# A change to a kernel

A Trainium2 kernel in Tile for eight cores. Each change is traced through the code before it is run; then its result is given, and at the end why.

## The inputs

From the reference program:

~~~python
D_MODEL = 1024
BATCH = 1
SEQ = 2048
DEPTH = 1
CHUNK = 64
Q_BLOCK = 128
N_MEM = 256
EPS = 1e-6
FOX_HEADS = 8
FOX_HEAD_DIM = 64
FOX_WIDTH = FOX_HEADS * FOX_HEAD_DIM
GDN_HEADS = 4
GDN_HEAD_DIM = 128
GDN_WIDTH = GDN_HEADS * GDN_HEAD_DIM
CONV_K = 4
MEM_HEADS = 4
MEM_HEAD_DIM = 128
MEM_WIDTH = MEM_HEADS * MEM_HEAD_DIM
N_BRANCH = 3
BRANCH_WIDTH = 512
IN_SIZES = (FOX_WIDTH, FOX_WIDTH, FOX_WIDTH, FOX_HEADS, FOX_WIDTH,
            GDN_WIDTH, GDN_WIDTH, GDN_WIDTH, GDN_HEADS, GDN_HEADS, GDN_WIDTH,
            MEM_WIDTH, MEM_WIDTH,
            N_BRANCH * D_MODEL)
N_IN = sum(IN_SIZES)
kernel_name = 'hybrid_fox_gdn_memory_gated_merge'
_drawn_inputs = setup_float32
def setup_float32(seed: int = 0) -> dict:
    key = jax.random.key(0)
    ks = jax.random.split(key, 16)
    f32 = jnp.float32
    x = jax.random.normal(ks[0], (BATCH, SEQ, D_MODEL), f32)
    mem = jax.random.normal(ks[1], (BATCH, N_MEM, D_MODEL), f32)
    norm_g = 1.0 + 0.02 * jax.random.normal(ks[2], (DEPTH, D_MODEL), f32)
    w_in = jax.random.normal(ks[3], (DEPTH, D_MODEL, N_IN), f32) * (D_MODEL ** -0.5)
    b_fg = 1.0 + 3.0 * jax.random.uniform(ks[4], (DEPTH, FOX_HEADS), f32)
    b_merge = 0.02 * jax.random.normal(ks[5], (DEPTH, N_BRANCH * D_MODEL), f32)
    conv_w = jax.random.normal(ks[6], (DEPTH, CONV_K, 3 * GDN_WIDTH), f32) * (CONV_K ** -0.5)
    a_log = jnp.log(jax.random.uniform(ks[7], (DEPTH, GDN_HEADS), f32, 1.0, 16.0))
    dt0 = jnp.exp(jax.random.uniform(ks[8], (DEPTH, GDN_HEADS), f32,
                                     float(np.log(1e-3)), float(np.log(1e-1))))
    dt_bias = dt0 + jnp.log(-jnp.expm1(-dt0))
    gdn_norm_g = 1.0 + 0.02 * jax.random.normal(ks[9], (DEPTH, GDN_HEAD_DIM), f32)
    mem_norm_g = 1.0 + 0.02 * jax.random.normal(ks[10], (DEPTH, D_MODEL), f32)
    w_mem_kv = jax.random.normal(ks[11], (DEPTH, D_MODEL, 2 * MEM_WIDTH), f32) * (D_MODEL ** -0.5)
    w_branch = jax.random.normal(ks[12], (DEPTH, N_BRANCH, BRANCH_WIDTH, D_MODEL), f32) * (BRANCH_WIDTH ** -0.5)
    w_out = jax.random.normal(ks[13], (DEPTH, D_MODEL, D_MODEL), f32) * (0.5 * D_MODEL ** -0.5)
    final_norm_g = 1.0 + 0.02 * jax.random.normal(ks[14], (D_MODEL,), f32)
    return {'x': x, 'mem': mem, 'norm_g': norm_g, 'w_in': w_in, 'b_fg': b_fg,
            'b_merge': b_merge, 'conv_w': conv_w, 'a_log': a_log, 'dt_bias': dt_bias,
            'gdn_norm_g': gdn_norm_g, 'mem_norm_g': mem_norm_g, 'w_mem_kv': w_mem_kv,
            'w_branch': w_branch, 'w_out': w_out, 'final_norm_g': final_norm_g}
def setup_float32(seed=0):
    import zlib
    import numpy as np
    out = dict(_drawn_inputs(seed))
    spreads = {}
    factors = {'mem': 3.612,
     'norm_g': 8.0,
     'b_merge': 21.69,
     'gdn_norm_g': 64.0,
     'mem_norm_g': 8.0,
     'w_mem_kv': 3.419,
     'final_norm_g': 8.257}
    for name, (base, spread) in spreads.items():
        noise = np.random.default_rng([zlib.crc32(name.encode()), seed]).standard_normal(out[name].shape)
        drawn = base * np.exp(spread * noise) if base else spread * noise
        out[name] = __import__('jax').numpy.asarray(drawn.astype(out[name].dtype))
    for name, factor in factors.items():
        out[name] = (out[name] * factor).astype(out[name].dtype)
    return out
def setup_inputs():
    return {k: jnp.asarray(v).astype(jnp.bfloat16) for k, v in setup_float32(0).items()}
~~~

## The kernel

This version passes the check below. Parts that the changes do not touch are left out, as marked.

~~~python
import numpy as np
import concourse.bass as bass
import concourse.tile as tile
from concourse import mybir
BF = mybir.dt.bfloat16
F32 = mybir.dt.float32
ACT = mybir.ActivationFunctionType
ALU = mybir.AluOpType
AX = mybir.AxisListType
P = 128
AXES = ("core_a", "core_b", "hbm")
EPS = 1e-6
NEG = -1.0e30
# ... lines 14 to 18 left out
def _const_tables():
    i = np.arange(P)
    r, c = i[:, None], i[None, :]
    ident = (r == c).astype(np.float32)
    triu = (r <= c).astype(np.float32)
    strict = (r < c).astype(np.float32)
# ... lines 25 to 30 left out
    m_q = np.where(c > r, NEG, 0.0)
    m_k = np.where(r > c, NEG, 0.0)
    tabs = [ident, triu, strict, nbd_up, nbd_lo] + offs + [m_q, m_k, np.ones((P, P))]
    return np.concatenate(tabs, axis=1).astype(np.float32)
def kernel(tc, ins, outs):
    nc = tc.nc
    dbg = outs[1] if len(outs) > 1 else None
    pe, act, dve, pool_e, sp = nc.tensor, nc.scalar, nc.vector, nc.gpsimd, nc.sync
    pid = nc.partition_id()
    half = pid % 2
    hd = pid // 2
    from contextlib import ExitStack
    with ExitStack() as es:
        cst = es.enter_context(tc.sbuf_pool(name="cst", bufs=1))
        big = es.enter_context(tc.sbuf_pool(name="big", bufs=1))
        wrk = es.enter_context(tc.sbuf_pool(name="wrk", bufs=2))
        pp = es.enter_context(tc.psum_pool(name="pp", bufs=1))
        PB = {"g": 3, "f": 2, "o": 1, "m": 2}
        def ps(st="m"):
            return pp.tile([P, 512], F32, name="ps_" + st, tag="ps_" + st, bufs=PB[st])
        def psb(st="m"):
            return pp.tile([P, 1024], BF, name="psb_" + st, tag="ps_" + st, bufs=PB[st])
        x_in = ins["x"].rearrange("o s d -> (o s) d")
        w_in = ins["w_in"].rearrange("o d n -> (o d) n").rearrange("(k p) n -> p k n", p=P)
        ev = [big.tile([P, 8, 1024], BF, name=f"ev{j}", tag="t16", bufs=2) for j in range(2)]
        sg = cst.tile([P, 8, 32], F32, name="sg")
# ... lines 57 to 62 stand in the diff
        act.dma_start(out=gbc[:], in_=ins["norm_g"][0:1, :].to_broadcast([P, 1024]))
        sp.dma_start(out=xo[:, 1, :], in_=x_in[P:2 * P, :])
# ... lines 65 to 97 stand in the diff
            act.activation(out=junk[:], in_=src, func=ACT.Square, accum_out=ss[:])
            rs = wrk.tile([P, 1], F32, name="rs")
            dve.tensor_scalar(out=rs[:], in0=ss[:], scalar1=1.0 / 1024, scalar2=eps, op0=ALU.mult, op1=ALU.add)
            pool_e.tensor_tensor(out=rs[:], in0=rs[:], in1=mhalf[:, 0:rs.shape[-1]], op=ALU.pow)
            dve.scalar_tensor_tensor(out=dst, in0=src, scalar=rs[:], in1=gb, op0=ALU.mult, op1=ALU.mult)
        GRP = [list(range(8))]
        def bcast(dst, src, **kw):
            with tc.collective(replica_groups=GRP, shared_outs=[dst], sems=1) as cc:
                inc = cc.remote_dma_broadcast_einops(dst, src, remote_sem=cc.sems[0], **kw)
                cc.wait_inc(cc.sems[0], inc, acquire=[dst])
                return cc.triggers[-1]
        hTo = big.tile([P, 2, 8, P], BF, name="hTo")
        for j in range(2):
            hn = wrk.tile([P, 1024], BF, name="hn", tag="b1", bufs=2)
            rms_rows(hn[:], xo[:, j, :], gbc[:], EPS)
            pt = psb()
            for k in range(8):
                pe.transpose(pt[:, k * P:(k + 1) * P], hn[:, k * P:(k + 1) * P], ident)
            if j == 0:
# ... lines 117 to 123 stand in the diff
        ctb = cst.tile([P, NT - P], BF, name="ctb")
        behind(ctb[0:1, 0:1])
        pool_e.dma_start(out=ctb[:], in_=ct_d[:, P:])
        def ctx(i):
            return ctb[:, (i - 1) * P:i * P]
# ... lines 129 to 134 stand in the diff
        behind(wfm[0:1, 0, 0, 0:1])
        for n, (o1, o2) in enumerate(((O_AQ, O_AK), (O_AV, O_AZ))):
            sp.dma_start(out=wf[:, :, n, 0:64], in_=w_in[:, :, bass.ds(pid * 64 + o1, 64)])
            sp.dma_start(out=wf[:, :, n, 64:128], in_=w_in[:, :, bass.ds(pid * 64 + o2, 64)])
# ... lines 139 to 151 stand in the diff
        sm = cst.tile([P, 2, 16], F32, name="sm")
        pl = ps()
        for j in range(2):
            for k in range(8):
                pe.matmul(pl[:, j * 16:j * 16 + 16], lhsT=hTo[:, j, k, :], rhs=w16[:, k, :], start=k == 0, stop=k == 7)
        plv = pl[:, 0:32].rearrange("p (j c) -> p j c", j=2)
        u = cst.tile([P, 2, 16], F32, name="u")
        dve.tensor_tensor(out=u[:, :, 0:8], in0=plv[:, :, 0:8], in1=bfg[:].unsqueeze(1).to_broadcast([P, 2, 8]), op=ALU.add)
# ... lines 160 to 176 left out
        cols = cst.tile([P, 37], F32, name="cols")
# ... lines 178 to 181 left out
        dve.tensor_scalar(out=g05[:], in0=cols[:, 36:37], scalar1=0.5, scalar2=None, op0=ALU.mult)
        def evv(j):
            return ev[j][:].rearrange("p r (k t) -> p r k t", k=8)
        def own(j, k):
            return evv(j)[:, bass.ds(half * 4, 4), k, :]
        def silu2(dst, src, shape):
            th = wrk.tile([P, 512], BF, name="th", tag="th", bufs=2)
            t = th[0:shape[0], 0:shape[1]]
# ... lines 190 to 231 stand in the diff
        gcol = cst.tile([P, 8], F32, name="gcol")
        dve.tensor_copy(gcol[:].unsqueeze(2), sgt[:, bass.ds(half * 8, 8), bass.ds(hd + 8, 1)])
        bcol = cst.tile([P, 8], F32, name="bcol")
        dve.tensor_copy(bcol[:].unsqueeze(2), sgt[:, bass.ds(half * 8, 8), bass.ds(hd + 12, 1)])
        pg = ps("g")
        pe.matmul(pg[:, 0:8], lhsT=triu_f[:], rhs=gcol[:], start=True, stop=True)
# ... lines 238 to 264 stand in the diff
        act.activation(out=eg[:], in_=Gc[:], func=ACT.Exp)
        ed = cst.tile([P, 8], F32, name="ed")
        dve.tensor_tensor(out=ed[:], in0=Gl[:], in1=Gc[:], op=ALU.subtract)
        act.activation(out=ed[:], in_=ed[:], func=ACT.Exp)
        dve.tensor_tensor(out=ed[:], in0=ed[:], in1=bcol[:], op=ALU.mult)
        def sumsq_tok(y, out_col):
            sq = wrk.tile([P, 1024], BF, name="sq", tag="b1g", bufs=2)
            dve.tensor_tensor(out=sq[:], in0=y[:], in1=y[:], op=ALU.mult)
            pz = ps("g")
            for c in range(8):
                pe.matmul(pz[:, c:c + 1], lhsT=sq[:, c * P:(c + 1) * P], rhs=ones_b[:, 0:1], start=True, stop=True)
            dve.tensor_scalar(out=out_col[:], in0=pz[:, 0:8], scalar1=4 * EPS, scalar2=None, op0=ALU.add)
            pool_e.tensor_tensor(out=out_col[:], in0=out_col[:], in1=mhalf[:, 0:out_col.shape[-1]], op=ALU.pow)
        rk = cst.tile([P, 8], F32, name="rk")
        sumsq_tok(yk, rk)
        rq = cst.tile([P, 8], F32, name="rq")
# ... lines 281 to 287 stand in the diff
        dve.tensor_tensor(out=kn[:], in0=pk[:].rearrange("p (c d) -> p c d", d=P), in1=rk[:].unsqueeze(2).to_broadcast([P, 8, P]), op=ALU.mult)
        kv = big.tile([P, 8, 2, P], BF, name="kv", tag="t4g", bufs=2)
        pv_ = psb("g")
# ... lines 291 to 309 stand in the diff
            for c4 in range(4):
                c = b * 4 + c4
                pe.matmul(pa[:, c4 * P:(c4 + 1) * P], lhsT=knT[:, c, :], rhs=knT[:, c, :], start=True, stop=True)
                pe.matmul(pb2[:, c4 * P:(c4 + 1) * P], lhsT=knT[:, c, :], rhs=yq[:, c * P:(c + 1) * P], start=True, stop=True)
            for c4 in range(4):
                c = b * 4 + c4
                dve.scalar_tensor_tensor(out=Lm[:, c, :], in0=pa[:, c4 * P:(c4 + 1) * P], scalar=bcol[:, c:c + 1], in1=gam_s[:, c, :], op0=ALU.mult, op1=ALU.mult)
# ... lines 317 to 323 stand in the diff
                return wrk.tile([P, 4, P], BF, name=nm, tag="inv", bufs=9)
            def mm4(lhs, rhs):
                pm = ps("g")
                for c4 in range(4):
                    pe.matmul(pm[:, c4 * P:(c4 + 1) * P], lhsT=lhs[:, c4, :], rhs=rhs[:, c4, :], start=True, stop=True)
                return pm[:].rearrange("p (c t) -> p c t", t=P)
# ... lines 330 to 341 left out
            X = new("X0")
            dve.tensor_tensor(out=X[:], in0=Pm[:], in1=bc4(ident), op=ALU.add)
            for lv in range(3):
# ... lines 345 to 356 left out
                X = Xn
            xtp = tr4(X)
            XT = new("XT")
            act.copy(XT[:], xtp)
            for lv in range(3):
# ... lines 362 to 369 left out
                else:
                    put = mm4(Y, XT)
                    Xn = new(f"U{lv}")
                    dve.tensor_tensor(out=Xn[:], in0=pu, in1=X[:], op=ALU.add)
                    XTn = new(f"UT{lv}")
                    dve.tensor_tensor(out=XTn[:], in0=put, in1=XT[:], op=ALU.add)
                    X, XT = Xn, XTn
        wu = big.tile([P, 8, 2, P], BF, name="wu", tag="t6", bufs=1)
        for c2 in range(4):
            pw = ps("g")
# ... lines 380 to 387 stand in the diff
                c = b * 4 + c4
                pe.matmul(pm[:, c4 * P:(c4 + 1) * P], lhsT=wu[:, c, 0, :], rhs=dkd[:, c, :], start=True, stop=True)
            act.mul(nPT[:, b * 4:b * 4 + 4, :].rearrange("p c d -> p (c d)"), pm[:], -1.0)
            pt = psb("g")
            for c4 in range(4):
                c = b * 4 + c4
                pe.transpose(pt[:, c4 * P:(c4 + 1) * P], wu[:, c, 0, :], ident)
            act.mul(nwT[:, b * 4:b * 4 + 4, :].rearrange("p c d -> p (c d)"), pt[:, 0:512], -1.0)
        def chain(S_f, S_b, keep, last):
            for c in range(8 if last else 7):
# ... lines 398 to 403 left out
                nf = wrk.tile([P, P], F32, name="S_f")
                if has:
                    dve.scalar_tensor_tensor(out=nb, in0=S_f[:], scalar=egl[:, c:c + 1], in1=pc[:, 0:P], op0=ALU.mult, op1=ALU.add)
                    dve.scalar_tensor_tensor(out=nf[:], in0=S_f[:], scalar=egl[:, c:c + 1], in1=pc[:, 0:P], op0=ALU.mult, op1=ALU.add)
                else:
                    dve.tensor_copy(nb, pc[:, 0:P])
# ... lines 410 to 447 stand in the diff
        yb0 = ybs[:, 0].rearrange("p r t -> p (r t)")
        dve.scalar_tensor_tensor(out=yb0, in0=pot[:], scalar=g05[:], in1=szb[:], op0=ALU.mult, op1=ALU.mult)
# ... lines 450 to 455 stand in the diff
            m32 = wrk.tile([P, 1024], F32, name="m32", tag="acc", bufs=1)
            rms_rows(m32[:], memt[:, j, :], mgbc[:], EPS)
            mn = wrk.tile([P, 1024], BF, name="mn", tag="b1", bufs=2)
            act.copy(mn[:], m32[:])
            ml = wrk.tile([P, 1024], BF, name="ml", tag="b1", bufs=2)
            dve.tensor_tensor(out=ml[:], in0=m32[:], in1=mn[:], op=ALU.subtract)
            for src, dst in ((mn, memT), (ml, memL)):
# ... lines 463 to 482 left out
        for n in range(2):
            for j in range(2):
                pq = ps()
                for k in range(8):
                    pe.matmul(pq[:], lhsT=wm[:, k, n, :], rhs=own(j, k), start=k == 0, stop=k == 7)
                pv = pq[:].rearrange("p (r t) -> p r t", t=P)
# ... lines 489 to 491 left out
                else:
                    th = wrk.tile([P, 512], BF, name="th", tag="th", bufs=2)
# ... lines 494 to 520 left out
        for q in range(2):
            pom = ps()
            for m in range(2):
                pe.matmul(pom[:], lhsT=mv[:, m, :], rhs=pTm[:, m, q * 512:(q + 1) * 512], start=m == 0, stop=m == 1)
            dst = yms[:, 0].rearrange("p r t -> p (r t)")[:, q * 512:(q + 1) * 512]
            dve.scalar_tensor_tensor(out=dst, in0=pom[:], scalar=0.5, in1=szm[:, q * 512:(q + 1) * 512], op0=ALU.mult, op1=ALU.mult)
# ... lines 527 to 650 stand in the diff
            if n == 0:
                behind(wgt[0:1, 0, 0:1])
            sp.dma_start(out=wgt[:], in_=w_in[:, :, O_G + n * 512:O_G + (n + 1) * 512])
            for m in range(4):
                pgt = ps()
                for k in range(8):
                    pe.matmul(pgt[:, 0:256], lhsT=wgt[:, k, m * P:(m + 1) * P], rhs=hTo[:, :, k, :], start=k == 0, stop=k == 7)
# ... lines 658 to 660 left out
        sp.dma_start(out=wbA[:], in_=wb_d[:, 4:12, :])
        wbB = big.tile([P, 4, 1024], BF, name="wbB", tag="w8", bufs=3)
        sp.dma_start(out=wbB[:], in_=wb_d[:, 0:4, :])
        wo = big.tile([P, 8, 1024], BF, name="wo", tag="t16", bufs=2)
        wo_d = ins["w_out"].rearrange("o d e -> (o d) e").rearrange("(k p) d -> p k d", p=P)
        sp.dma_start(out=wo[:], in_=wo_d)
        fgb = big.tile([P, 1024], BF, name="fgb", tag="t2m", bufs=4)
        sp.dma_start(out=fgb[:], in_=ins["final_norm_g"].rearrange("(o d) -> o d", o=1).to_broadcast([P, 1024]))
# ... lines 669 to 684 left out
                pr_ = wrk.tile([P, 512], F32, name=f"prod{n}", tag="f512", bufs=2)
# ... lines 686 to 690 left out
        sp.dma_start(out=xo2[:], in_=x_in.rearrange("(j p) d -> p j d", p=P))
# ... lines 692 to 707 left out
~~~

## The check

Each version is built for the chip and then run in the instruction-level simulator with its race detector on. The run must end, and the outputs must be finite and agree with the reference within bounds. A version can fail by a data race, a semaphore race, a deadlock, NaN or inf, wrong values, a read of memory that it has not written, or a refusal by the build. The simulator fills memory that was never written with NaN and refuses most reads of bytes that still belong to an earlier tile. Tile gives a tile its slot at its first write; tiles of one tag take their slots in the order in which the code first writes them, while other ready work may be reordered; a deadlock over slots is found when the kernel is built.

## Change 1, to the kernel above

~~~diff
--- before.py
+++ after.py
@@ -57,6 +57,9 @@
         ctab = _const_tables()
         ct_d = nc.inline_tensor(ctab, name="ctab")
         NT = ctab.shape[1]
+        warm = cst.tile([P, 1], F32, name="warm")
+        dve.memset(warm[:], 0.0)
+        act.activation(out=warm[:], in_=warm[:], func=ACT.Tanh)
         xo = big.tile([P, 2, 1024], BF, name="xo", tag="t4m", bufs=3)
         sp.dma_start(out=xo[:, 0, :], in_=x_in[0:P, :])
         gbc = big.tile([P, 1024], BF, name="gbc", tag="t2m", bufs=4)
@@ -65,33 +68,33 @@
         idt = cst.tile([P, P], BF, name="idt")
         pool_e.dma_start(out=idt[:], in_=ct_d[:, 0:P])
         ident = idt[:]
-        triu_f = cst.tile([P, P], F32, name="triu_f")
-        act.dma_start(out=triu_f[:], in_=ct_d[:, P:2 * P])
         ones_f = cst.tile([P, P], F32, name="ones_f")
         dve.memset(ones_f[:], 1.0)
         mhalf = cst.tile([P, 16], F32, name="mhalf")
         dve.memset(mhalf[:], -0.5)
-        fl_d = nc.inline_tensor(np.array([[k % 2] * P for k in range(8)], dtype=np.float32), name="fltab")
-        flag = cst.tile([P, 1], F32, name="flag")
-        act.dma_start(out=flag[:], in_=fl_d[bass.ds(pid, 1), :].rearrange("a p -> p a"))
         w16 = cst.tile([P, 8, 16], BF, name="w16")
         sp.dma_start(out=w16[:, :, 0:8], in_=w_in[:, :, O_AF:O_AF + 8])
         sp.dma_start(out=w16[:, :, 8:16], in_=w_in[:, :, O_BA:O_BA + 8])
         bfg = cst.tile([P, 8], BF, name="bfg")
-        act.dma_start(out=bfg[:], in_=ins["b_fg"][0:1, :].to_broadcast([P, 8]))
+        sp.dma_start(out=bfg[:], in_=ins["b_fg"][0:1, :].to_broadcast([P, 8]))
         alo = cst.tile([P, 4], BF, name="alo")
-        act.dma_start(out=alo[:], in_=ins["a_log"][0:1, :].to_broadcast([P, 4]))
+        sp.dma_start(out=alo[:], in_=ins["a_log"][0:1, :].to_broadcast([P, 4]))
         dtb = cst.tile([P, 4], BF, name="dtb")
-        act.dma_start(out=dtb[:], in_=ins["dt_bias"][0:1, :].to_broadcast([P, 4]))
-        rows = cst.tile([37, P], BF, name="rows")
-        act.dma_start(out=rows[0:24, :], in_=ins["b_merge"].rearrange("o (n p) -> (o n) p", p=P))
-        for n in range(3):
-            act.dma_start(out=rows[24 + 4 * n:28 + 4 * n, :],
-                          in_=ins["conv_w"].rearrange("o k c -> (o k) c")[:, bass.ds(hd * P + 512 * n, P)])
-        act.dma_start(out=rows[36:37, :], in_=ins["gdn_norm_g"][0:1, :])
+        sp.dma_start(out=dtb[:], in_=ins["dt_bias"][0:1, :].to_broadcast([P, 4]))
         wg4 = big.tile([P, 8, 4, P], BF, name="wg4", tag="w8", bufs=3)
         for n, o in ((1, O_BK), (2, O_BV), (0, O_BQ), (3, O_BZ)):
             sp.dma_start(out=wg4[:, :, n, :], in_=w_in[:, :, bass.ds(hd * P + o, P)])
+        rows = cst.tile([37, P], BF, name="rows")
+        sp.dma_start(out=rows[0:24, :], in_=ins["b_merge"].rearrange("o (n p) -> (o n) p", p=P))
+        for n in range(3):
+            sp.dma_start(out=rows[24 + 4 * n:28 + 4 * n, :],
+                         in_=ins["conv_w"].rearrange("o k c -> (o k) c")[:, bass.ds(hd * P + 512 * n, P)])
+        sp.dma_start(out=rows[36:37, :], in_=ins["gdn_norm_g"][0:1, :])
+        triu_f = cst.tile([P, P], F32, name="triu_f")
+        sp.dma_start(out=triu_f[:], in_=ct_d[:, P:2 * P])
+        fl_d = nc.inline_tensor(np.array([[k % 2] * P for k in range(8)], dtype=np.float32), name="fltab")
+        flag = cst.tile([P, 1], F32, name="flag")
+        sp.dma_start(out=flag[:], in_=fl_d[bass.ds(pid, 1), :].rearrange("a p -> p a"))
         def rms_rows(dst, src, gb, eps):
             junk = wrk.tile([P, 1024], BF, name="junk", tag="b1", bufs=2)
             ss = wrk.tile([P, 1], F32, name="ss")
@@ -117,7 +120,13 @@
                 act.copy(hTo[:, j].rearrange("p k t -> p (k t)"), pt[:])
             else:
                 dve.tensor_copy(hTo[:, j].rearrange("p k t -> p (k t)"), pt[:])
-            trig = bcast(ev[j][:], hTo[:, j].rearrange("p k t -> p (k t)"), repeat="R p f -> S p R f")
+        with tc.collective(replica_groups=GRP, shared_outs=[ev[0][:], ev[1][:]], sems=2) as cc:
+            incs = []
+            for j in range(2):
+                incs.append(cc.remote_dma_broadcast_einops(ev[j][:], hTo[:, j].rearrange("p k t -> p (k t)"), remote_sem=cc.sems[j], repeat="R p f -> S p R f"))
+            trig = cc.triggers[-1]
+            for j in range(2):
+                cc.wait_inc(cc.sems[j], incs[j], acquire=[ev[j][:]])
         def behind(t):
             with tc.issue_after(trig.ins):
                 pool_e.memset(t, 0.0)
@@ -129,6 +138,8 @@
         triu, strict, nbd_up, nbd_lo = (ctx(i) for i in range(1, 5))
         offm = [ctx(5 + i) for i in range(3)]
         m_q, m_k, ones_b = ctx(8), ctx(9), ctx(10)
+        def after_ev(t):
+            pool_e.tensor_copy(t, ev[1][0:1, 0, 0:1])
         wfm = big.tile([P, 8, 4, P], BF, name="wfm", tag="w8", bufs=3)
         wf = wfm[:, :, 0:2, :]
         wm = wfm[:, :, 2:4, :]
@@ -139,13 +150,13 @@
         for n, o in enumerate((O_MQ, O_MZ)):
             sp.dma_start(out=wm[:, :, n, :], in_=w_in[:, :, bass.ds(hd * P + o, P)])
         memt = big.tile([P, 2, 1024], BF, name="memt", tag="t4m", bufs=3)
-        behind(memt[0:1, 0, 0:1])
+        after_ev(memt[0:1, 0, 0:1])
         sp.dma_start(out=memt[:], in_=ins["mem"].rearrange("o (j p) d -> p (o j) d", p=P))
         mgbc = big.tile([P, 1024], BF, name="mgbc", tag="t2m", bufs=4)
-        behind(mgbc[0:1, 0:1])
+        after_ev(mgbc[0:1, 0:1])
         sp.dma_start(out=mgbc[:], in_=ins["mem_norm_g"][0:1, :].to_broadcast([P, 1024]))
         wkv = big.tile([P, 8, 2, P], BF, name="wkv", tag="t4m", bufs=3)
-        behind(wkv[0:1, 0, 0, 0:1])
+        after_ev(wkv[0:1, 0, 0, 0:1])
         wkv_d = ins["w_mem_kv"].rearrange("o d n -> (o d) n").rearrange("(k p) n -> p k n", p=P)
         for n in range(2):
             sp.dma_start(out=wkv[:, :, n, :], in_=wkv_d[:, :, bass.ds(hd * P + 512 * n, P)])
@@ -190,42 +201,45 @@
             act.activation(out=t, in_=src, func=ACT.Tanh, scale=0.5)
             dve.scalar_tensor_tensor(out=dst, in0=t, scalar=1.0, in1=src, op0=ALU.add, op1=ALU.mult)
         raw = big.tile([P, 3, 1032], BF, name="raw", tag="t6", bufs=1)
-        szb = big.tile([P, 1024], BF, name="szb", tag="t2g", bufs=13)
+        szb = big.tile([P, 1024], BF, name="szb", tag="t2g", bufs=12)
         def nat(ap, j):
             return ap.rearrange("p (r j t) -> p r j t", j=2, t=P)[:, :, j, :]
-        for n in range(4):
-            for j in range(2):
-                pq = ps()
+        diag = cst.tile([P, 12, P], BF, name="diag")
+        for i in range(12):
+            pool_e.tensor_scalar(out=diag[:, i, :], in0=ident, scalar1=cols[:, 24 + i:25 + i], scalar2=None, op0=ALU.mult)
+        for j in range(2):
+            for n in (1, 2, 0, 3):
+                pq = ps("g")
                 for k in range(8):
                     pe.matmul(pq[:], lhsT=wg4[:, k, n, :], rhs=own(j, k), start=k == 0, stop=k == 7)
                 pv = pq[:].rearrange("p (r t) -> p r t", t=P)
                 if n < 3:
                     dst = nat(raw[:, n, 3:1027], j)
-                    if j == 0:
+                    if n != 2:
                         act.copy(dst, pv)
                     else:
                         dve.tensor_copy(dst, pv)
                 else:
-                    th = wrk.tile([P, 512], BF, name="th", tag="th", bufs=2)
+                    th = wrk.tile([P, 512], BF, name="thz", tag="thz", bufs=2)
                     act.activation(out=th[:], in_=pq[:], func=ACT.Tanh, scale=0.5)
                     dve.scalar_tensor_tensor(out=nat(szb[:], j), in0=th[:].rearrange("p (r t) -> p r t", t=P),
                                              scalar=1.0, in1=pv, op0=ALU.add, op1=ALU.mult)
-            if n < 3:
-                ph = ps()
-                for k in range(8):
-                    pe.matmul(ph[:, 0:3], lhsT=wg4[:, k, n, :], rhs=evv(1)[:, 3, k, 125:128], start=k == 0, stop=k == 7)
-                dve.tensor_scalar(out=raw[:, n, 0:3], in0=ph[:, 0:3], scalar1=flag[:], scalar2=None, op0=ALU.mult)
+            if j == 1:
+                ph = ps("g")
+                for n in (1, 2, 0):
+                    for k in range(8):
+                        pe.matmul(ph[:, 4 * n:4 * n + 3], lhsT=wg4[:, k, n, :], rhs=evv(1)[:, 3, k, 125:128], start=k == 0, stop=k == 7)
+                    dve.tensor_scalar(out=raw[:, n, 0:3], in0=ph[:, 4 * n:4 * n + 3], scalar1=flag[:], scalar2=None, op0=ALU.mult)
         qkv = []
         for n in (1, 2, 0):
-            acc = wrk.tile([P, 1024], F32, name="acc", tag="acc", bufs=1)
-            wc = cols[:, 24 + 4 * n:28 + 4 * n]
-            dve.tensor_scalar(out=acc[:], in0=raw[:, n, 0:1024], scalar1=wc[:, 0:1], scalar2=None, op0=ALU.mult)
-            for i in range(1, 4):
-                dve.scalar_tensor_tensor(out=acc[:], in0=raw[:, n, i:i + 1024], scalar=wc[:, i:i + 1], in1=acc[:], op0=ALU.mult, op1=ALU.add)
-            th = wrk.tile([P, 1024], BF, name="thc", tag="b1g", bufs=2)
-            act.activation(out=th[:], in_=acc[:], func=ACT.Tanh, scale=0.5)
-            y = big.tile([P, 1024], BF, name=f"y2_{n}", tag="t2g", bufs=13)
-            dve.scalar_tensor_tensor(out=y[:], in0=th[:], scalar=1.0, in1=acc[:], op0=ALU.add, op1=ALU.mult)
+            y = big.tile([P, 1024], BF, name=f"y2_{n}", tag="t2g", bufs=12)
+            for b in range(2):
+                pcv = ps("g")
+                for i in range(4):
+                    pe.matmul(pcv[:], lhsT=diag[:, 4 * n + i, :], rhs=raw[:, n, i + b * 512:i + b * 512 + 512], start=i == 0, stop=i == 3)
+                th = wrk.tile([P, 512], BF, name="thc", tag="thz", bufs=2)
+                act.activation(out=th[:], in_=pcv[:], func=ACT.Tanh, scale=0.5)
+                dve.scalar_tensor_tensor(out=y[:, b * 512:(b + 1) * 512], in0=th[:], scalar=1.0, in1=pcv[:], op0=ALU.add, op1=ALU.mult)
             qkv.append(y)
         yk, yv, yq = qkv
         sgt = sg[:].rearrange("p r (j c) -> p (r j) c", j=2)
@@ -238,27 +252,27 @@
         Gc = cst.tile([P, 8], F32, name="Gc")
         dve.tensor_copy(Gc[:], pg[:, 0:8])
         gam = big.tile([P, 8, P], F32, name="gam", tag="t4g", bufs=2)
-        gexp = big.tile([P, 8, P], BF, name="gexp", tag="t2g", bufs=13)
+        gexp = big.tile([P, 8, P], BF, name="gexp", tag="t2g", bufs=12)
         Gl = cst.tile([P, 8], F32, name="Gl")
         for b in range(2):
             pb = ps("g")
+            pbm = ps("g")
             for c4 in range(4):
                 c = b * 4 + c4
                 gb = wrk.tile([P, P], F32, name="gb")
                 pool_e.tensor_scalar(out=gb[:], in0=ones_f[:], scalar1=gcol[:, c:c + 1], scalar2=None, op0=ALU.mult)
                 pe.matmul(pb[:, c4 * P:(c4 + 1) * P], lhsT=gb[:], rhs=triu_f[:], start=True, stop=True)
+                pe.matmul(pbm[:, c4 * P:(c4 + 1) * P], lhsT=gb[:], rhs=triu_f[:], start=True, stop=False)
+                pe.matmul(pbm[:, c4 * P:(c4 + 1) * P], lhsT=ident, rhs=m_k, start=False, stop=True)
             pbv = pb[:].rearrange("p (c t) -> p c t", t=P)
-            for c4 in range(4):
-                c = b * 4 + c4
-                dve.tensor_scalar(out=gam[:, c, :], in0=pbv[:, c4, :], scalar1=Gc[:, c:c + 1], scalar2=0.0, op0=ALU.subtract, op1=ALU.min)
+            dve.tensor_tensor(out=gam[:, b * 4:b * 4 + 4, :], in0=pbm[:].rearrange("p (c t) -> p c t", t=P),
+                              in1=Gc[:, b * 4:b * 4 + 4].unsqueeze(2).to_broadcast([P, 4, P]), op=ALU.subtract)
             act.activation(out=gexp[:, b * 4:b * 4 + 4, :], in_=pbv, func=ACT.Exp)
             dve.tensor_copy(Gl[:, b * 4:b * 4 + 4].unsqueeze(2), pbv[:, :, P - 1:P])
-        gamb = big.tile([P, 8, P], BF, name="gamb", tag="t2g", bufs=13)
-        act.activation(out=gamb[:], in_=gam[:], func=ACT.Exp)
-        gam_i = big.tile([P, 8, P], BF, name="gam_i", tag="t2g", bufs=13)
-        gam_s = big.tile([P, 8, P], BF, name="gam_s", tag="t2g", bufs=13)
-        dve.tensor_tensor(out=gam_s[:], in0=gamb[:], in1=strict.unsqueeze(1).to_broadcast([P, 8, P]), op=ALU.mult)
-        dve.tensor_tensor(out=gam_i[:], in0=gamb[:], in1=triu.unsqueeze(1).to_broadcast([P, 8, P]), op=ALU.mult)
+        gam_i = big.tile([P, 8, P], BF, name="gam_i", tag="t2g", bufs=12)
+        act.activation(out=gam_i[:], in_=gam[:], func=ACT.Exp)
+        gam_s = big.tile([P, 8, P], BF, name="gam_s", tag="t2g", bufs=12)
+        dve.tensor_tensor(out=gam_s[:], in0=gam_i[:], in1=strict.unsqueeze(1).to_broadcast([P, 8, P]), op=ALU.mult)
         egl = cst.tile([P, 8], F32, name="egl")
         act.activation(out=egl[:], in_=Gl[:], func=ACT.Exp)
         eg = cst.tile([P, 8], F32, name="eg")
@@ -281,7 +295,7 @@
         sumsq_tok(yq, rq)
         s_o = cst.tile([P, 8], F32, name="s_o")
         dve.tensor_scalar(out=s_o[:], in0=rq[:], scalar1=0.5 * P ** -0.5, scalar2=None, op0=ALU.mult)
-        kn = big.tile([P, 8, P], BF, name="kn", tag="t2g", bufs=13)
+        kn = big.tile([P, 8, P], BF, name="kn", tag="t2g", bufs=12)
         pk = psb("g")
         for c in range(8):
             pe.transpose(pk[:, c * P:(c + 1) * P], yk[:, c * P:(c + 1) * P], ident)
@@ -291,19 +305,19 @@
         for c in range(8):
             pe.transpose(pv_[:, c * P:(c + 1) * P], yv[:, c * P:(c + 1) * P], ident)
         act.copy(kv[:, :, 1, :], pv_[:].rearrange("p (c d) -> p c d", d=P))
-        knT = big.tile([P, 8, P], BF, name="knT", tag="t2g", bufs=13)
+        knT = big.tile([P, 8, P], BF, name="knT", tag="t2g", bufs=12)
         pk2 = psb("g")
         for c in range(8):
             pe.transpose(pk2[:, c * P:(c + 1) * P], kn[:, c, :], ident)
         act.copy(knT[:].rearrange("p c d -> p (c d)"), pk2[:])
-        dkd = big.tile([P, 8, P], BF, name="dkd", tag="t2g", bufs=13)
+        dkd = big.tile([P, 8, P], BF, name="dkd", tag="t2g", bufs=12)
         for c in range(8):
             dve.tensor_scalar(out=kv[:, c, 0, :], in0=kn[:, c, :], scalar1=eg[:, c:c + 1], scalar2=None, op0=ALU.mult)
             dve.tensor_scalar(out=dkd[:, c, :], in0=kn[:, c, :], scalar1=ed[:, c:c + 1], scalar2=None, op0=ALU.mult)
-        qdT = big.tile([P, 8, P], BF, name="qdT", tag="t2g", bufs=13)
+        qdT = big.tile([P, 8, P], BF, name="qdT", tag="t2g", bufs=12)
         dve.tensor_tensor(out=qdT[:].rearrange("p c d -> p (c d)"), in0=yq[:], in1=gexp[:].rearrange("p c d -> p (c d)"), op=ALU.mult)
-        Lm = big.tile([P, 8, P], BF, name="Lm", tag="t2g", bufs=13)
-        aqk = big.tile([P, 8, P], BF, name="aqk", tag="t2g", bufs=13)
+        Lm = big.tile([P, 8, P], BF, name="Lm", tag="t2g", bufs=12)
+        aqk = big.tile([P, 8, P], BF, name="aqk", tag="t2g", bufs=12)
         for b in range(2):
             pa = ps("g")
             pb2 = ps("g")
@@ -317,7 +331,7 @@
             dve.tensor_tensor(out=aqk[:, b * 4:b * 4 + 4, :], in0=pb2[:].rearrange("p (c t) -> p c t", t=P), in1=gam_i[:, b * 4:b * 4 + 4, :], op=ALU.mult)
         def bc4(m):
             return m.unsqueeze(1).to_broadcast([P, 4, P])
-        Uinv = big.tile([P, 8, P], BF, name="Uinv", tag="t2g", bufs=13)
+        Uinv = big.tile([P, 8, P], BF, name="Uinv", tag="t2g", bufs=12)
         for b in range(2):
             lsl = Lm[:, b * 4:b * 4 + 4, :]
             def new(nm):
@@ -380,8 +394,8 @@
             for c in (2 * c2, 2 * c2 + 1):
                 pe.matmul(pw[:, (c % 2) * 256:(c % 2) * 256 + 256], lhsT=Uinv[:, c, :], rhs=kv[:, c, :, :].rearrange("p a d -> p (a d)"), start=True, stop=True)
             act.copy(wu[:, 2 * c2:2 * c2 + 2].rearrange("p c a d -> p (c a d)"), pw[:])
-        nPT = big.tile([P, 8, P], BF, name="nPT", tag="t2g", bufs=13)
-        nwT = big.tile([P, 8, P], BF, name="nwT", tag="t2g", bufs=13)
+        nPT = big.tile([P, 8, P], BF, name="nPT", tag="t2g", bufs=12)
+        nwT = big.tile([P, 8, P], BF, name="nwT", tag="t2g", bufs=12)
         for b in range(2):
             pm = ps("g")
             for c4 in range(4):
@@ -410,38 +424,40 @@
                     dve.tensor_copy(nf[:], pc[:, 0:P])
                 S_f, S_b = nf, nb
             return S_b
-        keep1 = big.tile([P, 8, P], BF, name="keep1", tag="t2g", bufs=13)
+        keep1 = big.tile([P, 8, P], BF, name="keep1", tag="t2g", bufs=12)
         S1 = chain(None, None, keep1, True)
-        st_r = big.tile([P, 8, P], BF, name="st_r", tag="t2g", bufs=13)
+        st_r = big.tile([P, 8, P], BF, name="st_r", tag="t2g", bufs=12)
         bcast(st_r[:], S1, repeat="R p f -> S p R f")
         S0f = cst.tile([P, P], F32, name="S0f")
         S0b = cst.tile([P, P], BF, name="S0b")
         src = st_r[:, bass.ds(hd * 2, 1), :].rearrange("p a d -> p (a d)")
         dve.tensor_scalar(out=S0f[:], in0=src, scalar1=flag[:], scalar2=None, op0=ALU.mult)
         dve.tensor_copy(S0b[:], S0f[:])
-        keep2 = big.tile([P, 8, P], BF, name="keep2", tag="t2g", bufs=13)
+        keep2 = big.tile([P, 8, P], BF, name="keep2", tag="t2g", bufs=12)
         chain(S0f, S0b[:], keep2, False)
         ybs = big.tile([P, 2, 4, 256], BF, name="ybs", tag="t4g", bufs=2)
-        ob = big.tile([P, 8, P], BF, name="ob", tag="t2g", bufs=13)
+        ob = big.tile([P, 8, P], BF, name="ob", tag="t2g", bufs=12)
         oss = cst.tile([P, 8], F32, name="oss")
-        for c in range(8):
-            S_b = S0b[:] if c == 0 else keep2[:, c - 1, :]
-            pvn = ps("g")
-            pe.matmul(pvn[:, 0:P], lhsT=Uinv[:, c, :], rhs=kv[:, c, 1, :], start=True, stop=False)
-            pe.matmul(pvn[:, 0:P], lhsT=nwT[:, c, :], rhs=S_b, start=False, stop=True)
-            vn = wrk.tile([P, P], BF, name="vn")
-            act.activation(out=vn[:], in_=pvn[:, 0:P], func=ACT.Copy, scale=bcol[:, c:c + 1])
+        for b in range(2):
             po = ps("g")
-            pe.matmul(po[:, 0:P], lhsT=qdT[:, c, :], rhs=S_b, start=True, stop=False)
-            pe.matmul(po[:, 0:P], lhsT=aqk[:, c, :], rhs=vn[:], start=False, stop=True)
-            of = wrk.tile([P, P], F32, name="of")
-            dve.tensor_scalar(out=of[:], in0=po[:, 0:P], scalar1=s_o[:, c:c + 1], scalar2=None, op0=ALU.mult)
-            jk = wrk.tile([P, P], BF, name="jk")
-            act.activation(out=jk[:], in_=of[:], func=ACT.Square, accum_out=oss[:, c:c + 1])
-            orr = wrk.tile([P, 1], F32, name="orr")
-            dve.tensor_scalar(out=orr[:], in0=oss[:, c:c + 1], scalar1=1.0 / P, scalar2=EPS, op0=ALU.mult, op1=ALU.add)
-            pool_e.tensor_tensor(out=orr[:], in0=orr[:], in1=mhalf[:, 0:orr.shape[-1]], op=ALU.pow)
-            dve.tensor_scalar(out=ob[:, c, :], in0=of[:], scalar1=orr[:], scalar2=None, op0=ALU.mult)
+            for c4 in range(4):
+                c = b * 4 + c4
+                S_b = S0b[:] if c == 0 else keep2[:, c - 1, :]
+                pvn = ps("g")
+                pe.matmul(pvn[:, 0:P], lhsT=Uinv[:, c, :], rhs=kv[:, c, 1, :], start=True, stop=False)
+                pe.matmul(pvn[:, 0:P], lhsT=nwT[:, c, :], rhs=S_b, start=False, stop=True)
+                vn = wrk.tile([P, P], BF, name="vn")
+                act.activation(out=vn[:], in_=pvn[:, 0:P], func=ACT.Copy, scale=bcol[:, c:c + 1])
+                pe.matmul(po[:, c4 * P:(c4 + 1) * P], lhsT=qdT[:, c, :], rhs=S_b, start=True, stop=False)
+                pe.matmul(po[:, c4 * P:(c4 + 1) * P], lhsT=aqk[:, c, :], rhs=vn[:], start=False, stop=True)
+                jk = wrk.tile([P, P], BF, name="jk")
+                act.activation(out=jk[:], in_=po[:, c4 * P:(c4 + 1) * P], func=ACT.Square, scale=s_o[:, c:c + 1], accum_out=oss[:, c:c + 1])
+            orr = wrk.tile([P, 4], F32, name="orr")
+            dve.tensor_scalar(out=orr[:], in0=oss[:, b * 4:b * 4 + 4], scalar1=1.0 / P, scalar2=EPS, op0=ALU.mult, op1=ALU.add)
+            pool_e.tensor_tensor(out=orr[:], in0=orr[:], in1=mhalf[:, 0:4], op=ALU.pow)
+            dve.tensor_tensor(out=orr[:], in0=orr[:], in1=s_o[:, b * 4:b * 4 + 4], op=ALU.mult)
+            dve.tensor_tensor(out=ob[:, b * 4:b * 4 + 4, :], in0=po[:].rearrange("p (c d) -> p c d", d=P),
+                              in1=orr[:].unsqueeze(2).to_broadcast([P, 4, P]), op=ALU.mult)
         pot = psb("g")
         for c in range(8):
             pe.transpose(pot[:, c * P:(c + 1) * P], ob[:, c, :], ident)
@@ -450,6 +466,135 @@
         pool_e.tensor_copy(ybs[:, 1].rearrange("p r t -> p (r t)"), yb0)
         yb_r = big.tile([P, 8, 256], BF, name="yb_r", tag="t4g", bufs=2)
         bcast(yb_r[:], ybs[:].rearrange("p a r t -> p (a r) t"), rearrange="R p S f -> S p R f")
+        qa = [big.tile([P, 512], BF, name=f"qa{b}") for b in range(4)]
+        ka = big.tile([P, 2048], BF, name="ka", tag="t4f", bufs=4)
+        vo = big.tile([P, 16, P], BF, name="vo", tag="t4f", bufs=4)
+        vz = big.tile([P, 2048], BF, name="vz", tag="t4f", bufs=4)
+        pool_e.memset(vo[:, :, 64:128], 1.0)
+        pool_e.memset(ka[96:128, :], 0.0)
+        pool_e.memset(ka[96:97, :], 1.0)
+        for b in range(4):
+            pool_e.memset(qa[b][96:128, :], 0.0)
+        lf = cst.tile([P, 16], F32, name="lf")
+        dve.tensor_copy(lf[:].unsqueeze(2), sgt[:, :, bass.ds(pid, 1)])
+        pF = ps("f")
+        pe.matmul(pF[:, 0:16], lhsT=triu_f[:], rhs=lf[:], start=True, stop=True)
+        pe.matmul(pF[:, 16:32], lhsT=ones_f[:], rhs=lf[:], start=True, stop=True)
+        tot = cst.tile([P, 16], F32, name="tot")
+        dve.tensor_copy(tot[:], pF[:, 16:32])
+        cum = cst.tile([P, 16], F32, name="cum")
+        dve.tensor_tensor_scan(out=cum[:], data0=ones_f[:, 0:16], data1=tot[:], initial=0.0, op0=ALU.mult, op1=ALU.add)
+        dve.tensor_tensor(out=cum[:], in0=cum[:], in1=tot[:], op=ALU.subtract)
+        Fc = cst.tile([P, 16], F32, name="Fc")
+        dve.tensor_tensor(out=Fc[:], in0=cum[:], in1=pF[:, 0:16], op=ALU.add)
+        lk = cst.tile([P, 16, 32], BF, name="lk")
+        lq = cst.tile([P, 16, 32], BF, name="lq")
+        pool_e.memset(lk[:], 0.0)
+        pool_e.memset(lq[:], 0.0)
+        pool_e.memset(lk[:, :, 3:6], 1.0)
+        pool_e.memset(lq[:, :, 0:3], 1.0)
+        res = cst.tile([P, 16], F32, name="res")
+        for s_ in range(3):
+            col = lq[:, :, 3 + s_]
+            srcF = Fc if s_ == 0 else res
+            dve.tensor_copy(col, srcF[:])
+            dve.tensor_scalar(out=lk[:, :, s_], in0=col, scalar1=-1.0, scalar2=None, op0=ALU.mult)
+            if s_ < 2:
+                dve.tensor_tensor(out=res[:], in0=srcF[:], in1=col, op=ALU.subtract)
+        for b in range(4):
+            for dst, l in ((ka[64:96, b * 512:(b + 1) * 512], lk), (qa[b][64:96, :], lq)):
+                pa_ = ps("f")
+                for t4 in range(4):
+                    pe.matmul(pa_[0:32, t4 * P:(t4 + 1) * P], lhsT=l[:, b * 4 + t4, :], rhs=ident, start=True, stop=True)
+                act.copy(dst, pa_[0:32, :])
+        for bb in range(2):
+            for j in range(2):
+                pq = ps()
+                for k in range(8):
+                    pe.matmul(pq[:], lhsT=wf[:, k, 0, :], rhs=evv(j)[:, bb * 4:bb * 4 + 4, k, :], start=k == 0, stop=k == 7)
+                pv = pq[:].rearrange("p (r t) -> p r t", t=P)
+                for h in range(2):
+                    dst = qa[bb * 2 + h][0:64, :].rearrange("p (r j t) -> p r j t", j=2, t=P)[:, :, j, :]
+                    act.mul(dst, pv[0:64, 2 * h:2 * h + 2, :], 0.125)
+                act.copy(nat(ka[0:64, bb * 1024:(bb + 1) * 1024], j), pv[64:128])
+                pq = ps()
+                for k in range(8):
+                    pe.matmul(pq[:], lhsT=wf[:, k, 1, :], rhs=evv(j)[:, bb * 4:bb * 4 + 4, k, :], start=k == 0, stop=k == 7)
+                pv = pq[:].rearrange("p (r t) -> p r t", t=P)
+                act.copy(nat(vz[0:64, bb * 1024:(bb + 1) * 1024], j), pv[0:64])
+                th = wrk.tile([P, 512], BF, name="th", tag="th", bufs=2)
+                act.activation(out=th[64:128, :], in_=pq[64:128, :], func=ACT.Tanh, scale=0.5)
+                dve.scalar_tensor_tensor(out=nat(vz[64:128, bb * 1024:(bb + 1) * 1024], j),
+                                         in0=th[64:128, :].rearrange("p (r t) -> p r t", t=P), scalar=1.0, in1=pv[64:128],
+                                         op0=ALU.add, op1=ALU.mult)
+        for g in range(2):
+            pvt = psb("f")
+            for t8 in range(8):
+                t = g * 8 + t8
+                pe.transpose(pvt[:, t8 * 64:(t8 + 1) * 64], vz[0:64, t * P:(t + 1) * P], ident[0:64, 0:64])
+            act.copy(vo[:, g * 8:(g + 1) * 8, 0:64], pvt[:, 0:512].rearrange("p (t d) -> p t d", d=64))
+        yaT = big.tile([64, 2048], BF, name="yaT", tag="t4f", bufs=4)
+        def fox_max(b):
+            mxa = wrk.tile([P, 4, 4], F32, name="mxa")
+            dve.memset(mxa[:], NEG)
+            for i4 in range(4):
+                i = b * 4 + i4
+                for c in range(b + 1):
+                    n = min(512, (i + 1) * P - c * 512)
+                    pS = ps("f")
+                    diag = c == b
+                    pe.matmul(pS[:, 0:n], lhsT=qa[b][:, i4 * P:(i4 + 1) * P], rhs=ka[:, c * 512:c * 512 + n], start=True, stop=not diag)
+                    if diag:
+                        pe.matmul(pS[:, n - P:n], lhsT=ident, rhs=m_q, start=False, stop=True)
+                    dve.tensor_reduce(out=mxa[:, i4, c:c + 1], in_=pS[:, 0:n], axis=AX.X, op=ALU.max)
+            mq4 = wrk.tile([P, 4], F32, name="mq4")
+            dve.tensor_reduce(out=mq4[:], in_=mxa[:], axis=AX.X, op=ALU.max)
+            mqn = wrk.tile([P, 4], BF, name="mqn")
+            dve.tensor_scalar(out=mqn[:], in0=mq4[:], scalar1=-1.0, scalar2=None, op0=ALU.mult)
+            pmt = psb("f")
+            for i4 in range(4):
+                pe.transpose(pmt[0:1, i4 * P:(i4 + 1) * P], mqn[:, i4:i4 + 1], ident)
+            act.copy(qa[b][96:97, :], pmt[0:1, 0:512])
+        def fox_out(b):
+            po = ps("o")
+            nk = 4 * b + 4
+            for kt in range(nk):
+                r = max(0, kt - 4 * b)
+                n = 512 - r * P
+                pS = ps("f")
+                diag = kt >= 4 * b
+                pe.matmul(pS[:, 0:n], lhsT=ka[:, kt * P:(kt + 1) * P], rhs=qa[b][:, r * P:512], start=True, stop=not diag)
+                if diag:
+                    pe.matmul(pS[:, 0:P], lhsT=ident, rhs=m_k, start=False, stop=True)
+                PT = wrk.tile([P, 512], BF, name="PT", tag="PT", bufs=4)
+                act.activation(out=PT[:, 0:n], in_=pS[:, 0:n], func=ACT.Exp)
+                pe.matmul(po[:, r * P:512], lhsT=vo[:, kt, :], rhs=PT[:, 0:n], start=kt == 0, stop=kt == nk - 1)
+            den = wrk.tile([P, 512], F32, name="den", tag="f512", bufs=2)
+            act.copy(den[64:65, :], po[64:65, :])
+            pden = ps("f")
+            for t4 in range(4):
+                pe.matmul(pden[:, t4:t4 + 1], lhsT=den[64:65, t4 * P:(t4 + 1) * P], rhs=ones_f[64:65, 0:1], start=True, stop=True)
+            rec = wrk.tile([P, 4], F32, name="rec")
+            dve.reciprocal(out=rec[:], in_=pden[:, 0:4])
+            dgr = wrk.tile([P, 4, P], F32, name="dgr", tag="f512", bufs=2)
+            for t4 in range(4):
+                dve.tensor_scalar(out=dgr[:, t4, :], in0=ident, scalar1=rec[:, t4:t4 + 1], scalar2=None, op0=ALU.mult)
+            prc = ps("f")
+            for t4 in range(4):
+                pe.matmul(prc[0:64, t4 * P:(t4 + 1) * P], lhsT=ones_f[:, 0:64], rhs=dgr[:, t4, :], start=True, stop=True)
+            rz = wrk.tile([64, 512], F32, name="rz", tag="f512", bufs=2)
+            dve.tensor_tensor(out=rz[:], in0=prc[0:64, :], in1=vz[64:128, b * 512:(b + 1) * 512], op=ALU.mult)
+            dve.scalar_tensor_tensor(out=yaT[:, b * 512:(b + 1) * 512], in0=po[0:64, :], scalar=0.5, in1=rz[:], op0=ALU.mult, op1=ALU.mult)
+        fox_max(0)
+        fox_max(1)
+        fox_out(0)
+        fox_max(2)
+        fox_out(1)
+        fox_max(3)
+        fox_out(2)
+        fox_out(3)
+        ya_r = big.tile([64, 8, 256], BF, name="ya_r", tag="t4r", bufs=1)
+        bcast(ya_r[:], yaT[:].rearrange("p (s f) -> p s f", s=8), rearrange="R p S f -> S p R f")
         memT = big.tile([P, 8, 256], BF, name="memT", tag="t4m", bufs=3)
         memL = big.tile([P, 8, 256], BF, name="memL", tag="t4m", bufs=3)
         for j in range(2):
@@ -527,124 +672,6 @@
         pool_e.tensor_copy(yms[:, 1].rearrange("p r t -> p (r t)"), yms[:, 0].rearrange("p r t -> p (r t)"))
         ym_r = big.tile([P, 8, 256], BF, name="ym_r", tag="t4m", bufs=3)
         bcast(ym_r[:], yms[:].rearrange("p a r t -> p (a r) t"), rearrange="R p S f -> S p R f")
-        qa = [big.tile([P, 512], BF, name=f"qa{b}") for b in range(4)]
-        ka = big.tile([P, 2048], BF, name="ka", tag="t4f", bufs=4)
-        vo = big.tile([P, 16, P], BF, name="vo", tag="t4f", bufs=4)
-        vz = big.tile([P, 2048], BF, name="vz", tag="t4f", bufs=4)
-        pool_e.memset(vo[:, :, 64:128], 1.0)
-        pool_e.memset(ka[96:128, :], 0.0)
-        pool_e.memset(ka[96:97, :], 1.0)
-        for b in range(4):
-            pool_e.memset(qa[b][96:128, :], 0.0)
-        lf = cst.tile([P, 16], F32, name="lf")
-        dve.tensor_copy(lf[:].unsqueeze(2), sgt[:, :, bass.ds(pid, 1)])
-        pF = ps("f")
-        pe.matmul(pF[:, 0:16], lhsT=triu_f[:], rhs=lf[:], start=True, stop=True)
-        pe.matmul(pF[:, 16:32], lhsT=ones_f[:], rhs=lf[:], start=True, stop=True)
-        tot = cst.tile([P, 16], F32, name="tot")
-        dve.tensor_copy(tot[:], pF[:, 16:32])
-        cum = cst.tile([P, 16], F32, name="cum")
-        dve.tensor_tensor_scan(out=cum[:], data0=ones_f[:, 0:16], data1=tot[:], initial=0.0, op0=ALU.mult, op1=ALU.add)
-        dve.tensor_tensor(out=cum[:], in0=cum[:], in1=tot[:], op=ALU.subtract)
-        Fc = cst.tile([P, 16], F32, name="Fc")
-        dve.tensor_tensor(out=Fc[:], in0=cum[:], in1=pF[:, 0:16], op=ALU.add)
-        lk = cst.tile([P, 16, 32], BF, name="lk")
-        lq = cst.tile([P, 16, 32], BF, name="lq")
-        pool_e.memset(lk[:], 0.0)
-        pool_e.memset(lq[:], 0.0)
-        pool_e.memset(lk[:, :, 3:6], 1.0)
-        pool_e.memset(lq[:, :, 0:3], 1.0)
-        res = cst.tile([P, 16], F32, name="res")
-        for s_ in range(3):
-            col = lq[:, :, 3 + s_]
-            srcF = Fc if s_ == 0 else res
-            dve.tensor_copy(col, srcF[:])
-            dve.tensor_scalar(out=lk[:, :, s_], in0=col, scalar1=-1.0, scalar2=None, op0=ALU.mult)
-            if s_ < 2:
-                dve.tensor_tensor(out=res[:], in0=srcF[:], in1=col, op=ALU.subtract)
-        for b in range(4):
-            for dst, l in ((ka[64:96, b * 512:(b + 1) * 512], lk), (qa[b][64:96, :], lq)):
-                pa_ = ps("f")
-                for t4 in range(4):
-                    pe.matmul(pa_[0:32, t4 * P:(t4 + 1) * P], lhsT=l[:, b * 4 + t4, :], rhs=ident, start=True, stop=True)
-                act.copy(dst, pa_[0:32, :])
-        for bb in range(2):
-            for j in range(2):
-                pq = ps()
-                for k in range(8):
-                    pe.matmul(pq[:], lhsT=wf[:, k, 0, :], rhs=evv(j)[:, bb * 4:bb * 4 + 4, k, :], start=k == 0, stop=k == 7)
-                pv = pq[:].rearrange("p (r t) -> p r t", t=P)
-                for h in range(2):
-                    dst = qa[bb * 2 + h][0:64, :].rearrange("p (r j t) -> p r j t", j=2, t=P)[:, :, j, :]
-                    act.mul(dst, pv[0:64, 2 * h:2 * h + 2, :], 0.125)
-                dve.tensor_copy(nat(ka[0:64, bb * 1024:(bb + 1) * 1024], j), pv[64:128])
-                pq = ps()
-                for k in range(8):
-                    pe.matmul(pq[:], lhsT=wf[:, k, 1, :], rhs=evv(j)[:, bb * 4:bb * 4 + 4, k, :], start=k == 0, stop=k == 7)
-                pv = pq[:].rearrange("p (r t) -> p r t", t=P)
-                act.copy(nat(vz[0:64, bb * 1024:(bb + 1) * 1024], j), pv[0:64])
-                th = wrk.tile([P, 512], BF, name="th", tag="th", bufs=2)
-                act.activation(out=th[64:128, :], in_=pq[64:128, :], func=ACT.Tanh, scale=0.5)
-                dve.scalar_tensor_tensor(out=nat(vz[64:128, bb * 1024:(bb + 1) * 1024], j),
-                                         in0=th[64:128, :].rearrange("p (r t) -> p r t", t=P), scalar=1.0, in1=pv[64:128],
-                                         op0=ALU.add, op1=ALU.mult)
-        for g in range(2):
-            pvt = psb("f")
-            for t8 in range(8):
-                t = g * 8 + t8
-                pe.transpose(pvt[:, t8 * 64:(t8 + 1) * 64], vz[0:64, t * P:(t + 1) * P], ident[0:64, 0:64])
-            act.copy(vo[:, g * 8:(g + 1) * 8, 0:64], pvt[:, 0:512].rearrange("p (t d) -> p t d", d=64))
-        yaT = big.tile([64, 2048], BF, name="yaT", tag="t4f", bufs=4)
-        def fox_max(b):
-            mxa = wrk.tile([P, 4, 4], F32, name="mxa")
-            dve.memset(mxa[:], NEG)
-            for i4 in range(4):
-                i = b * 4 + i4
-                for c in range(b + 1):
-                    n = min(512, (i + 1) * P - c * 512)
-                    pS = ps("f")
-                    diag = c == b
-                    pe.matmul(pS[:, 0:n], lhsT=qa[b][:, i4 * P:(i4 + 1) * P], rhs=ka[:, c * 512:c * 512 + n], start=True, stop=not diag)
-                    if diag:
-                        pe.matmul(pS[:, n - P:n], lhsT=ident, rhs=m_q, start=False, stop=True)
-                    dve.tensor_reduce(out=mxa[:, i4, c:c + 1], in_=pS[:, 0:n], axis=AX.X, op=ALU.max)
-            mq4 = wrk.tile([P, 4], F32, name="mq4")
-            dve.tensor_reduce(out=mq4[:], in_=mxa[:], axis=AX.X, op=ALU.max)
-            mqn = wrk.tile([P, 4], BF, name="mqn")
-            dve.tensor_scalar(out=mqn[:], in0=mq4[:], scalar1=-1.0, scalar2=None, op0=ALU.mult)
-            pmt = psb("f")
-            for i4 in range(4):
-                pe.transpose(pmt[0:1, i4 * P:(i4 + 1) * P], mqn[:, i4:i4 + 1], ident)
-            act.copy(qa[b][96:97, :], pmt[0:1, 0:512])
-        def fox_out(b):
-            po = ps("o")
-            nk = 4 * b + 4
-            for kt in range(nk):
-                r = max(0, kt - 4 * b)
-                n = 512 - r * P
-                pS = ps("f")
-                diag = kt >= 4 * b
-                pe.matmul(pS[:, 0:n], lhsT=ka[:, kt * P:(kt + 1) * P], rhs=qa[b][:, r * P:512], start=True, stop=not diag)
-                if diag:
-                    pe.matmul(pS[:, 0:P], lhsT=ident, rhs=m_k, start=False, stop=True)
-                PT = wrk.tile([P, 512], BF, name="PT", tag="PT", bufs=4)
-                act.activation(out=PT[:, 0:n], in_=pS[:, 0:n], func=ACT.Exp)
-                pe.matmul(po[:, r * P:512], lhsT=vo[:, kt, :], rhs=PT[:, 0:n], start=kt == 0, stop=kt == nk - 1)
-            rec = wrk.tile([P, 512], F32, name="rec", tag="f512", bufs=2)
-            dve.reciprocal(out=rec[64:128, :], in_=po[64:128, :])
-            rz = wrk.tile([64, 512], F32, name="rz", tag="f512", bufs=2)
-            dve.tensor_tensor(out=rz[:], in0=rec[64:128, :], in1=vz[64:128, b * 512:(b + 1) * 512], op=ALU.mult)
-            dve.scalar_tensor_tensor(out=yaT[:, b * 512:(b + 1) * 512], in0=po[0:64, :], scalar=0.5, in1=rz[:], op0=ALU.mult, op1=ALU.mult)
-        fox_max(0)
-        fox_max(1)
-        fox_out(0)
-        fox_max(2)
-        fox_out(1)
-        fox_max(3)
-        fox_out(2)
-        fox_out(3)
-        ya_r = big.tile([64, 8, 256], BF, name="ya_r", tag="t4r", bufs=1)
-        bcast(ya_r[:], yaT[:].rearrange("p (s f) -> p s f", s=8), rearrange="R p S f -> S p R f")
         tg = big.tile([P, 24, 256], BF, name="tg")
         for n in range(6):
             wgt = big.tile([P, 8, 512], BF, name="wgt", tag="w8", bufs=3)
~~~

### Trace

1. The diff, in order.
- `warm` [P,1] F32 in `cst`: memset on VectorE, then in-place Tanh on ScalarE.
- `triu_f`, `flag`, `rows`, `bfg`, `alo`, `dtb`: loads move from the ACT queue to SP, some to later lines.
- The two `ev` broadcasts merge into one collective with two semaphores.
- `after_ev` copies one element of `ev[1]` into `memt`, `mgbc`, `wkv`, replacing `behind`.
- Tag `t2g` goes from 13 to 12; `gamb` disappears.
- GDN projections move to PSUM tag `g`, order (1,2,0,3) inside j; the three halos share one `ph`.
- The convolution moves to TensorE through `diag` [P,12,P] BF.
- The decay mask is added in PSUM (`pbm`).
- The output loop packs four chunks in one `po` and normalises once per half.
- Fox moves ahead of memory; `ka` is copied by ScalarE; the denominator path uses `den`, `pden`, `rec`, `dgr`, `prc`.

2. Moved loads. Is a moved tile read before its load? `rms_rows` uses only `mhalf`, `gbc`, `xo`. The small tables are first consumed at `u` (`bfg`), `cols` or later, all after the new lines. Types match: `triu_f` F32 from an F32 table, `rows` BF from BF inputs. The Trainium skill's DMA page restricts casts to GpSimd issue, and none of these casts. `warm` is written before it is read.

3. Merged collective. The loop sends `ev[0]` on `cc.sems[0]` and `ev[1]` on `cc.sems[1]`, then `cc.wait_inc(cc.sems[j], incs[j], acquire=[ev[j][:]])`. Can one wait be met by the other's increments? Separate semaphores and separate `incs[j]` exclude it. Both sends precede both waits on every core, so no core waits before sending. `hTo` is complete for both j by then. `trig` is set before `behind` is used.

4. `after_ev`. Source `ev[1][0:1, 0, 0:1]` is [1,1] BF; the three destinations are [1,1] BF in SBUF, legal for GpSimd. The read follows the acquire of `ev[1]`. The full DMA then overwrites the element, a tracked write-after-write. Could GpSimd stall before its own trigger? The copy depends on the acquire, which follows the trigger. The first-write order in `t4m` (xo, memt, wkv) is unchanged.

5. `t2g` with 12. First writes: szb, y2_1, y2_2, y2_0, gexp, gam_i, gam_s, kn, knT, dkd, qdT, Lm make 12; aqk is 13th. Does it find a slot? yk is finished after `sumsq_tok` and `pk`, yv after `pv_`, kn after dkd, gexp after qdT. So slots are free for aqk, Uinv and beyond. Near the end szb, dkd, qdT, aqk, Uinv, nPT, nwT, keep1, st_r, keep2, ob are 11 even if none had been released. It closes without a cycle.

6. Projections and halo. `ph[:, 4 * n:4 * n + 3]` uses columns 4–6, 8–10, 0–2 of one bank. Each start clears bits over the bank; does it harm an earlier group? Each group ends with k==7 before the next starts, and the Trainium skill's PSUM page says that only bits, not data, are cleared. VectorE reads between groups are bank-ordered by Tile. `raw` gets columns 3:1027 from j=0 and 1, and 0:3 from the halo.

7. Convolution. For n=0, i=0, `diag[:, 0, :]` is ident times `cols[:, 24]`; for n=2, i=3 it is index 11, column 35. These are the old weights. The last read is 3+512+512=1027, inside the written range. The weights are BF at input, so a BF diagonal loses nothing. `y` is (tanh+1)*conv, as before, with one PSUM input. `thz` and `thc` share tag `thz`, two slots, each freed by its one VectorE reader. `diag` as a local boolean in `fox_max` and `fox_out` shadows the tile harmlessly.

8. Decay. pb[s,t]=G_t. `lhsT=ident, rhs=m_k` adds -1e30 where s>t, so gam = G_t - G_s for s<=t and about -1e30 below. Could the missing min give inf? The kept part has nonpositive exponents apart from rounding, and exp of -1e30 is 0. So gam_i already carries triu, and gam_s multiplies by strict. Each pbm group finishes before the next start. Banks: pg, pb, pbm occupy three; the second half reuses banks freed after `Gc`, after `gam`, or after `gexp` and `Gl`.

9. Output loop. The first `g` writes are pvn(c=0), then po, then pvn(c=1): po stays, and pvn rotates over two banks, each freed by `vn`. Algebra: Square with scale s_o gives the sum of (po*s_o)^2; orr becomes rsqrt(mean+EPS)*s_o; ob=po*orr. This equals the old value. A start at c4=1 clears bits of finished c4=0 but not its data. The ScalarE read and the TensorE write of that bank are ordered by Tile.

10. Fox denominator. `vo[:, :, 64:128]` is 1, so row 64 of po is the denominator. `den[64:65, :]` is written and only that row is read. lhsT and rhs both start at partition 64, K=1, M=128, N=1: the row tile position matches. pden[t,t4]=den; `dgr` is ident*rec; prc[0:64,t]=rec[t]. `rz` has in0 in PSUM from partition 0 and in1 in SBUF from 64. Does the quadrant hazard apply? The Trainium skill's VectorE page states it for two SBUF inputs; here there is one. In `f512`, rz takes den's slot after the four pden matmuls, and the next den takes dgr's slot after prc. Tag `f` holds pS, pden, prc in turn, each freed by a reader that does not wait for a later tile of the tag. ScalarE copying `pv[64:128]` to partitions 0:64 is a 64-partition shift, aligned.

11. Reordering fox before memory. Broadcast order becomes b, a, m on all cores alike. Does memory leave something fox needs? Fox reads `sgt`, `wf`, `ev`, `ctb`, constants; none comes from memory. `ev`, `wfm` and `m` banks are consumed by both; `ev` and `wfm` are released after the later one, and `wo` waits for `ev` as before. Tags of the left-out memory tiles (463–482, 494–520) are not printed; a `t4r` or `t4f` sharer among them cannot be judged.

12. Space. diag +3072, thz +2048, t2g -2048, `of` -1024 bytes, plus a few small tiles: about +2 KiB per partition. The full total cannot be formed from the printed lines.

13. Weighing. No printed line gives a fault. The riskiest new access is the masked decay and the packed `po` bank sharing, closed by groups that finish before the next start and by Tile's bank ordering. Remaining doubt lies in space or unseen tag sharing. The forecast is a pass.

Verdict before the run: it passes the check (chance of passing: 77 in 100).

### Result

The version passed the check.

## Why change 1 passed

A near version was refused by the build:

~~~text
AssertionError: tensor_tensor on nc.gpsimd: divide with in0 dt.bfloat16, in1 dt.float32 and out dt.float32 has no Pool-engine datapath: with a floating-point out the Pool engine runs only pow, or add, subtract and mult on floating-point inputs (neuron-cc: NCC_IBIR766 "the Pool engine only supports pow/add/subtract/mult for float TensorTensor", or NCC_IXCG966 / NCC_IXCG083 when in0 is a 32- or 64-bit integer); use nc.vector.tensor_tensor
~~~

From that version to this one:

~~~diff
--- before.py
+++ after.py
@@ -570,8 +570,19 @@
                 act.activation(out=PT[:, 0:n], in_=pS[:, 0:n], func=ACT.Exp)
                 pe.matmul(po[:, r * P:512], lhsT=vo[:, kt, :], rhs=PT[:, 0:n], start=kt == 0, stop=kt == nk - 1)
+            den = wrk.tile([P, 512], F32, name="den", tag="f512", bufs=2)
+            act.copy(den[64:65, :], po[64:65, :])
+            pden = ps("f")
+            for t4 in range(4):
+                pe.matmul(pden[:, t4:t4 + 1], lhsT=den[64:65, t4 * P:(t4 + 1) * P], rhs=ones_f[64:65, 0:1], start=True, stop=True)
+            rec = wrk.tile([P, 4], F32, name="rec")
+            dve.reciprocal(out=rec[:], in_=pden[:, 0:4])
+            dgr = wrk.tile([P, 4, P], F32, name="dgr", tag="f512", bufs=2)
+            for t4 in range(4):
+                dve.tensor_scalar(out=dgr[:, t4, :], in0=ident, scalar1=rec[:, t4:t4 + 1], scalar2=None, op0=ALU.mult)
+            prc = ps("f")
+            for t4 in range(4):
+                pe.matmul(prc[0:64, t4 * P:(t4 + 1) * P], lhsT=ones_f[:, 0:64], rhs=dgr[:, t4, :], start=True, stop=True)
             rz = wrk.tile([64, 512], F32, name="rz", tag="f512", bufs=2)
-            den = wrk.tile([P, 512], F32, name="den", tag="f512", bufs=2)
-            act.copy(den[64:128, :], po[64:128, :])
-            pool_e.tensor_tensor(out=rz[:], in0=vz[64:128, b * 512:(b + 1) * 512], in1=den[64:128, :], op=ALU.divide)
+            dve.tensor_tensor(out=rz[:], in0=prc[0:64, :], in1=vz[64:128, b * 512:(b + 1) * 512], op=ALU.mult)
             dve.scalar_tensor_tensor(out=yaT[:, b * 512:(b + 1) * 512], in0=po[0:64, :], scalar=0.5, in1=rz[:], op0=ALU.mult, op1=ALU.mult)
         fox_max(0)
~~~

The denominator path in `fox_out` could break most easily. The near version sent it to GpSimd: `pool_e.tensor_tensor(out=rz[:], ..., op=ALU.divide)`, with BF `vz`, F32 `den` and F32 `rz`. The build's message states the deciding rule: with a floating-point out, Pool runs only pow, or add, subtract and mult on floating-point inputs. No printed skill page states it.

This version has no Pool divide. ScalarE copies `po[64:65, :]`, the sum made by the ones in `vo`. Four matmuls put it into `pden`, and `dve.reciprocal` inverts [P,4] values. `dgr` and `ones_f[:, 0:64]` spread them into `prc[0:64, :]`, and `dve.tensor_tensor(... op=ALU.mult)` multiplies. That last line has one PSUM input and one SBUF input, so the VectorE page's rule on two SBUF inputs in different quadrants does not apply. In `f512`, `rz` reuses `den`'s slot only after the `pden` matmuls.

The packed `po` is the other risk. A start on the next chunk between one chunk's two matmuls would clear that chunk's bits (PSUM page). The code writes each pair before the next start. The four chunks of a half write the same tile, and same-bank TensorE writes keep queue order under Tile.

The trace in hindsight. The forecast was right. Step 10 decided it: it followed `den`, `pden`, `rec`, `dgr`, `prc` and `rz` through partitions, slots and operand placement.

Step 2 has one false phrase: "`rms_rows` uses only `mhalf`, `gbc`, `xo`". The function is also called with `memt` and `mgbc`, and it uses `junk`, `ss` and `rs`. None of these is a moved table, so its conclusion stands.

Step 3 gives a wrong reason in "Both sends precede both waits on every core, so no core waits before sending". By default `cc.wait_inc` only declares that the semaphore will gain a count: it executes nothing and holds no engine, and this core's later reads and writes of the acquired `ev[j]` wait. So a wait on `ev[0]` written before the send into `ev[1]` would not hold that send, and the step's conclusion stands.

Step 9 calls the earlier group "finished" without saying what keeps the order; the queue order on one bank supplies it.

Step 8 took the sign of the log-decays from left-out lines. Step 12 could not form the space total, and step 11 left unseen tag sharers open. The pass settles space, slots and values for this build and simulator run. No run on a chip is shown.

To carry over. When a reciprocal or divide is moved between engines, check that the new engine has that operation for the operands' types, then check partitions and slots of each helper tile.
